# A change to a kernel

A Trainium2 kernel in raw Bass. Each change is traced through the code before it is run; then its result is given, and at the end why.

## The inputs

From the reference program:

~~~python
D_MODEL = 2048
BATCH = 1
SEQ = 256
DEPTH = 1
CHUNK = 64
MIX_WIDTH = D_MODEL
GMLP_WIDTH = MIX_WIDTH // 2
GMLP_GROUPS = 8
GMLP_GROUP_DIM = GMLP_WIDTH // GMLP_GROUPS
GMLP_BLOCK = 128
MLA_WIDTH = MIX_WIDTH - GMLP_WIDTH
MLA_HEADS = 8
QK_NOPE_DIM = 128
QK_ROPE_DIM = 64
V_HEAD_DIM = MLA_WIDTH // MLA_HEADS
Q_LORA_RANK = 512
KV_LORA_RANK = 256
QK_HEAD_DIM = QK_NOPE_DIM + QK_ROPE_DIM
D_FF = 4 * D_MODEL
ROPE_THETA = 10000.0
EPS = 1e-6
Q_BLOCK = 128
N_MOD = 6
IN_SPLITS = (GMLP_WIDTH, GMLP_WIDTH, Q_LORA_RANK, KV_LORA_RANK, QK_ROPE_DIM)
IN_PROJ = sum(IN_SPLITS)
kernel_name = "hybrid_gmlp_mla_sandwich_adaln_block"
_drawn_inputs = setup_inputs
def setup_inputs(seed: int = 0) -> dict:
    key = jax.random.key(seed)
    ks = jax.random.split(key, 24)
    f32 = jnp.float32
    L = DEPTH
    def nrm(k, shape, s):
        return jax.random.normal(k, shape, f32) * s
    def gain(k, n):
        return 1.0 + 0.05 * jax.random.normal(k, (L, n), f32)
    return {
        "x": jax.random.normal(ks[0], (BATCH, SEQ, D_MODEL), f32),
        "c": jax.random.normal(ks[1], (BATCH, D_MODEL), f32),
        "positions": jnp.broadcast_to(jnp.arange(SEQ, dtype=jnp.int32)[None, :], (BATCH, SEQ)),
        "w_ada": nrm(ks[2], (L, D_MODEL, N_MOD * D_MODEL), 0.5 * D_MODEL ** -0.5),
        "b_ada": nrm(ks[3], (L, N_MOD * D_MODEL), 0.02),
        "pre_norm1_g": gain(ks[4], D_MODEL),
        "w_in": nrm(ks[5], (L, D_MODEL, IN_PROJ), D_MODEL ** -0.5),
        "ln_v_g": gain(ks[6], GMLP_WIDTH),
        "ln_v_b": nrm(ks[7], (L, GMLP_WIDTH), 0.02),
        "w_s": nrm(ks[8], (L, GMLP_GROUPS, GMLP_BLOCK, GMLP_BLOCK), 0.5 * GMLP_BLOCK ** -0.5),
        "b_s": 1.0 + 0.05 * jax.random.normal(ks[9], (L, GMLP_GROUPS, GMLP_BLOCK), f32),
        "q_norm_g": gain(ks[10], Q_LORA_RANK),
        "w_q_b": nrm(ks[11], (L, Q_LORA_RANK, MLA_HEADS * QK_HEAD_DIM), Q_LORA_RANK ** -0.5),
        "kv_norm_g": gain(ks[12], KV_LORA_RANK),
        "w_kv_b": nrm(ks[13], (L, KV_LORA_RANK, MLA_HEADS * (QK_NOPE_DIM + V_HEAD_DIM)), KV_LORA_RANK ** -0.5),
        "grp_norm_a_g": gain(ks[14], GMLP_WIDTH),
        "grp_norm_b_g": gain(ks[15], MLA_WIDTH),
        "w_o": nrm(ks[16], (L, MIX_WIDTH, D_MODEL), MIX_WIDTH ** -0.5),
        "post_norm1_g": gain(ks[17], D_MODEL),
        "pre_norm2_g": gain(ks[18], D_MODEL),
        "w_ff1": nrm(ks[19], (L, D_MODEL, D_FF), D_MODEL ** -0.5),
        "w_ff2": nrm(ks[20], (L, D_FF, D_MODEL), D_FF ** -0.5),
        "post_norm2_g": gain(ks[21], D_MODEL),
    }
def setup_inputs(seed=0):
    import zlib
    import numpy as np
    out = dict(_drawn_inputs(seed))
    spreads = {}
    factors = {'pre_norm1_g': 4.306,
     'ln_v_g': 32.022,
     'ln_v_b': 171.533,
     'b_s': 29.183,
     'q_norm_g': 8.0,
     'kv_norm_g': 5.636,
     'grp_norm_a_g': 5.523,
     'grp_norm_b_g': 5.557,
     'post_norm1_g': 3.896,
     'pre_norm2_g': 3.614,
     'post_norm2_g': 3.985}
    for name, (base, spread) in spreads.items():
        noise = np.random.default_rng([zlib.crc32(name.encode()), seed]).standard_normal(out[name].shape)
        drawn = base * np.exp(spread * noise) if base else spread * noise
        out[name] = __import__('jax').numpy.asarray(drawn.astype(out[name].dtype))
    for name, factor in factors.items():
        out[name] = (out[name] * factor).astype(out[name].dtype)
    return out
~~~

## The kernel

This version passes the check below. Parts that the changes do not touch are left out, as marked.

~~~python
import concourse.bass as bass
from concourse import mybir
from contextlib import ExitStack
P = 128
SEQ = 256
D = 2048
KT = D // P
CHUNK = 64
GW = 1024
GROUPS = 8
HEADS = 8
NOPE, ROPE, VD = 128, 64, 128
QL, KVL = 512, 256
QHD = NOPE + ROPE
DFF = 8192
FT = DFF // P
EPS = 1e-6
NEG = -1e30
ROPE_THETA = 10000.0
UNIT = 2048
RING = 4
COLS = {}
# ... lines 23 to 27 left out
NCOLS = _at
C_IDENT, C_SWAP, C_FREQ, NCONST = 0, 128, 256, 257
TWO_PI = (6.28125, 0.0019350051879882812, 3.0199159819504e-07)
ROUND = 12582912.0
PI = 3.1415925
NORMS = {"x": 8, "kv": 1, "q": 2, "a": 4, "m": 4, "y": 8, "x1": 8, "f": 8}
FOLDED = ("y", "f")
NORM_NUMBER = {_name: _i for _i, _name in enumerate(NORMS)}
CHUNKS = ([("x", _j) for _j in range(8)] + [("kv", 0), ("q", 0), ("q", 1), ("m", 0), ("m", 1), ("m", 2)]
          + [("a", _j) for _j in range(4)] + [("m", 3)]
          + [(_name, _j) for _name in ("y", "x1", "f") for _j in range(8)])
W_ROPE = KT
W_U = W_ROPE + 1
W_O = W_U + 8
W_F1A = W_O + 16
W_F1 = W_F1A + KT
TILES_A = 12
TURNS = (FT - TILES_A) // 4
W_F2 = W_F1 + 4 * TURNS
ITEMS = ([("in", k) for k in range(KT)] + [("rope", 0), ("u", 0), ("u", 1), ("kvb", 0), ("kvb", 1)]
         + [("qb", i) for i in range(4)] + [("u", i) for i in range(2, 8)] + [("wo", i) for i in range(16)]
         + [("f1", k) for k in range(KT)])
ADA_AFTER = {("in", 12): 1, ("in", 13): 1, ("in", 14): 1, ("in", 15): 2, ("rope", 0): 1, ("u", 0): 1, ("u", 1): 1,
# ... lines 51 to 53 left out
LATE_AFTER = {("wo", 7 + i): (i,) for i in range(8)}
LATE_AFTER.update({("wo", 15): (8, 9, 10), ("f1", 1): (11, 12), ("f1", 2): (13,), ("f1", 3): (14,), ("f1", 4): (15,)})
LATE_COUNT = 16
LATE_SUM = 5
STREAM = []
ADA_UNITS = {}
# ... lines 60 to 66 left out
ADA_COUNT = _at
RING_NUMBER = {_item: _i for _i, _item in enumerate(STREAM)}
N_FF1 = len(STREAM)
N_FF2 = N_FF1 + 4 * TURNS
ADA_HALVES = [(2 * D, 32), (2 * D + 1024, 40), (4 * D, 64), (3 * D, 48)]
LATE_HALVES = [(4 * D + 1024, 72), (3 * D + 1024, 56)]
G2_AFTER = (9, 12, 15)
CONV_AFTER = {6: 3}
SPLIT_NUMBER = {"in": 0, "rope": W_ROPE, "u": W_U, "wo": W_O, "f1": W_F1A}
SPLIT_ITEMS = {SPLIT_NUMBER[_kind] + _i: (_kind, _i) for _kind, _i in ITEMS if _kind in SPLIT_NUMBER}
def block_kernel(nc, A, out):
    f32, f32r, i32 = mybir.dt.float32, mybir.dt.float32r, mybir.dt.int32
    ALU = mybir.AluOpType
    ACT = mybir.ActivationFunctionType
    AX = mybir.AxisListType
# ... lines 82 to 84 left out
    with ctx:
        def sb(name, shape, dt=f32):
            return ctx.enter_context(nc.sbuf_tensor(name, shape, dt))
        def sem(name):
            return ctx.enter_context(nc.semaphore(name))
# ... lines 90 to 104 left out
        gate1 = sb("gate1", [P, KT])
        gate2 = sb("gate2", [P, KT])
        cosT = sb("cosT", [P, SEQ])
        sinT = sb("sinT", [P, SEQ])
        std = sb("std", [P, SEQ])
        R = sb("R", [P, SEQ])
# ... lines 111 to 122 left out
        ps = ctx.enter_context(nc.psum_tensor("ps", [P, 8, 512], f32))
# ... lines 124 to 129 left out
        def region(lo, n):
            return big[:, lo:lo + n]
# ... lines 132 to 150 left out
        y_t = y_all.rearrange("p (t n) -> p t n", n=SEQ)
        f_t = region(0, 4096).rearrange("p (t n) -> p t n", n=SEQ)
        h1 = big
        small_in = sem("small_in")
# ... lines 155 to 173 left out
        mod_sum = sem("mod_sum")
        mod_read = sem("mod_read")
        act32_ready = sem("act32_ready")
        ahi_ready = sem("ahi_ready")
        alo_ready = sem("alo_ready")
        sq_ready = sem("sq_ready")
        sq_folded = sem("sq_folded")
        sq_used = sem("sq_used")
        std_ready = sem("std_ready")
        inv_ready = sem("inv_ready")
        ang_ready = sem("ang_ready")
        trig_ready = sem("trig_ready")
        lat_ready = sem("lat_ready")
        vgelu_ready = sem("vgelu_ready")
        vstat_ready = sem("vstat_ready")
        vstd_ready = sem("vstd_ready")
        vnorm_ready = sem("vnorm_ready")
        latn_ready = sem("latn_ready")
        rope_raw = sem("rope_raw")
        proj_ready = sem("proj_ready")
        proj_out = sem("proj_out")
        b3_ready = sem("b3_ready")
        b3_read = sem("b3_read")
        pe_rot = sem("pe_rot")
        u_out = sem("u_out")
        s_ready = sem("s_ready")
        nb_ready = sem("nb_ready")
        exp_ready = sem("exp_ready")
        p_ready = sem("p_ready")
        pt_ready = sem("pt_ready")
        pt_out = sem("pt_out")
        pv_ready = sem("pv_ready")
        m_out = sem("m_out")
        gelu_u = sem("gelu_u")
        gm_ready = sem("gm_ready")
        gm_out = sem("gm_out")
        y_half = sem("y_half")
        y_out = sem("y_out")
        gate_ready = sem("gate_ready")
        x1_ready = sem("x1_ready")
        z_ready = sem("z_ready")
        relu_ready = sem("relu_ready")
        h1_ready = sem("h1_ready")
        g2_sum = sem("g2_sum")
        g2_ready = sem("g2_ready")
        f_ready = sem("f_ready")
        f_out = sem("f_out")
        o_ready = sem("o_ready")
        act_step = sem("act_step")
        dve_step = sem("dve_step")
        G2_BASE = ADA_COUNT + LATE_COUNT
        H1_DONE = TILES_A // 2 + 2 * TURNS
        def col(name, t=0, n=1):
            return cols[:, COLS[name][0] + t:COLS[name][0] + t + n]
        def consumer(n):
            if n >= N_FF1:
                return lo_ready, W_F1 + n - N_FF1 + 1
            kind, i = STREAM[n]
            if kind == "ada":
                return ada_used, i + 1
            if kind == "late":
                return ada_used, ADA_COUNT + i + 1
            if kind == "kvb":
                return proj_ready, 6 * (i + 1)
            if kind == "qb":
                return proj_ready, 12 + 3 * (i + 1)
            return lo_ready, SPLIT_NUMBER[kind] + i + 1
        def arrivals(n):
            return 16 * (n // RING + 1)
        def arrived(eng, n):
            eng.wait_ge(raw_in[n % RING], arrivals(n))
        block = ctx.enter_context(nc.Block())
        @block.sync
        def _(sp):
            def load_ada(q, r):
                for part in range(2):
                    if q:
                        if r == 0:
                            sp.wait_ge(ada_pe_used, q)
                        else:
                            sp.wait_ge(acc_step, 24 * (q - 1) + 8 * r - 1 + part)
                    c0 = (1 - part) * D + q * 512
                    sp.dma_start(ada_ring[:, 2 * r + part, :].rearrange("p (k c) -> p k c", c=512),
                                 w_ada[r * 512:(r + 1) * 512, c0:c0 + 512].rearrange("(k p) c -> p k c", p=P)
                                 ).then_inc(ada_in[2 * r + part], 16)
            def slot_free(n):
                if n >= RING:
                    sp.wait_ge(*consumer(n - RING))
            load_ada(0, 0)
            sp.dma_start(xT[:, :, :], A["xT"].rearrange("(t p) n -> p t n", p=P)).then_inc(x_in, 16)
            for r in range(1, 4):
                load_ada(0, r)
            sp.wait_ge(trig_ready, 2)
            for n, (kind, i) in enumerate(STREAM):
                if kind == "in" and 2 <= i < 14:
# ... lines 269 to 277 left out
                elif kind in ("u", "wo"):
                    dst = slot.rearrange("p (k c) -> p k c", c=512)
                    r0, c0 = (i % 4) * 512, (i // 4) * 512
                    src = (w_in if kind == "u" else w_o)[r0:r0 + 512, c0:c0 + 512].rearrange("(k p) c -> p k c", p=P)
                elif kind == "kvb":
                    dst = slot.rearrange("p (k c) -> p k c", c=1024)
# ... lines 284 to 287 left out
                elif kind == "f1":
                    dst, src = slot[:, 0:TILES_A * P], w_ff1[i * P:(i + 1) * P, 0:TILES_A * P]
                else:
                    if kind == "ada":
                        c0, r0 = ADA_HALVES[i // 8][0], (i % 8) * 256
                    else:
                        c0, r0 = LATE_HALVES[i // 8][0], (i % 8) * 256
                    dst = slot.rearrange("p (k c) -> p k c", c=1024)
                    src = w_ada[r0:r0 + 256, c0:c0 + 1024].rearrange("(k p) c -> p k c", p=P)
                sp.dma_start(dst, src).then_inc(raw_in[n % RING], 16)
            def load_ff1(i, j, after):
                sp.wait_ge(*after)
                s = (N_FF1 + j) % RING
                c0 = i * 1024 + (TILES_A * P + (j // 4) * 512)
                r0 = (j % 4) * 512
                sp.dma_start(raw[:, s, :].rearrange("p (k c) -> p k c", c=512),
                             w_ff1[r0:r0 + 512, bass.ds(c0, 512)].rearrange("(k p) c -> p k c", p=P)
                             ).then_inc(raw_in[s], 16)
# ... lines 306 to 314 left out
            def load_ff2(i, j, n):
                sp.wait_ge(lo_ready, n)
                s = (N_FF2 + j) % RING
                sp.dma_start(raw[:, s, :], w_ff2[bass.ds(i * 512 + j * P, P), :]).then_inc(raw_in[s], 16)
# ... lines 319 to 327 left out
        def _(pool):
            nc.gpsimd.memset(ones[:, :], 1.0).then_inc(consts_ready, 1)
            nc.gpsimd.memset(eps[:, :], EPS).then_inc(consts_ready, 1)
            pool.wait_ge(consts_ready, 2)
            pool.wait_ge(gm_in, 32)
            nc.gpsimd.memset(wsT.rearrange("p (g i) -> p g i", i=P)[CHUNK:P, :, 0:CHUNK], 0.0).then_inc(ws_masked, 1)
            pool.wait_ge(ws_masked, 1)
            pool.wait_ge(late_sum, 1)
            nc.gpsimd.memset(acc[:, :, :], 0.0).then_inc(acc_cleared, 1)
            pool.wait_ge(gm_out, 8)
            pool.dma_start(ada_g2[:, :], w_ada[0:P, 5 * D:6 * D]).then_inc(g2_in, 16)
            with pool.Fori(1, KT) as row:
                pool.wait_ge(ada_used, row + G2_BASE)
                pool.dma_start(ada_g2[:, :], w_ada[bass.ds(row * P, P), 5 * D:6 * D]).then_inc(g2_in, 16)
        @block.scalar
        def _(act):
            steps = [0]
            def link(ins):
                steps[0] += 1
                ins.then_inc(act_step, 1)
                act.wait_ge(act_step, steps[0])
# ... lines 349 to 355 left out
            def split_hi(w):
                n = RING_NUMBER[SPLIT_ITEMS[w]] if w < W_F1 else N_FF1 + w - W_F1
                arrived(act, n)
                if w >= 2:
                    act.wait_ge(w_used, w - 1)
                src, dst = raw[:, n % RING, :], w_hi[:, w % 2, :]
                if w < KT or w >= W_F1A and w < W_F1:
                    width = 1792 if w < KT else TILES_A * P
                    src, dst = src[:, 0:width], dst[:, 0:width]
                elif w == W_ROPE:
                    for r in range(2):
                        ins = nc.scalar.activation(
                            dst.rearrange("p (k r c) -> p k r c", r=2, c=64)[:, :, r, :],
                            src[:, 0:1024].rearrange("p (k c) -> p k c", c=64), ACT.Copy)
                    ins.then_inc(hi_ready, 1)
                    return
                nc.scalar.activation(dst, src, ACT.Copy).then_inc(hi_ready, 1)
            def act_hi(n, slot, shift=None):
                act.wait_ge(act32_ready, n + 1)
                if shift is None:
                    ins = nc.scalar.activation(a_hi[:, slot, :], h32[:, n % 2, :], ACT.Copy)
                else:
                    ins = nc.scalar.activation(a_hi[:, slot, :], h32[:, n % 2, :], ACT.Identity,
                                               bias=mods[:, shift + slot:shift + slot + 1])
                ins.then_inc(ahi_ready, 1)
            def squares(name, j, src):
                g = CHUNKS.index((name, j))
                if g >= 2:
                    act.wait_ge(sq_used, g - 1)
                dst = sqb[:, g % 2, :]
                if len(src.shape) == 3:
                    dst = dst.rearrange("p (t n) -> p t n", t=2)
                nc.scalar.activation(dst, src, ACT.Square).then_inc(sq_ready, 1)
            def make_std(name, width, src):
                i = NORM_NUMBER[name]
                act.wait_ge(sq_used, CHUNKS.index((name, NORMS[name] - 1)) + 1)
                if i:
                    act.wait_ge(inv_ready, i)
                nc.scalar.activation(std[:, :], src, ACT.Sqrt, bias=eps[:, 0:1], scale=1.0 / width).then_inc(std_ready, 1)
            act.wait_ge(ang_ready, 1)
            nc.scalar.activation(sinT[:, :], rope_a[:, 0, :], ACT.Sin).then_inc(trig_ready, 1)
# ... lines 397 to 406 left out
            act.wait_ge(w_used, KT)
            nc.scalar.activation(kv_lat.rearrange("p t n -> p (t n)"), ps[:, 6, :], ACT.Copy).then_inc(lat_ready, 1)
            nc.scalar.activation(q_lat.rearrange("p t n -> p (t n)"), ps[:, 4:6, :].rearrange("p b n -> p (b n)"),
                                 ACT.Copy).then_inc(lat_ready, 1)
            act.wait_ge(lat_ready, 2)
            act.wait_ge(acc_step, 96)
# ... lines 413 to 418 left out
            act.wait_ge(w_used, W_ROPE + 1)
            nc.scalar.activation(k_pe, ps[:, 7, 0:SEQ], ACT.Copy).then_inc(rope_raw, 1)
            squares("q", 1, q_lat[:, 2:4, :].rearrange("p t n -> p (t n)"))
            make_std("kv", KVL, ps[:, 6, 0:SEQ])
# ... lines 423 to 426 left out
            def u_evac(q):
                act.wait_ge(w_used, W_U + 4 * q + 4)
                nc.scalar.activation(u_all[:, q * 1024:(q + 1) * 1024],
                                     ps[:, 4 + 2 * q:6 + 2 * q, :].rearrange("p b n -> p (b n)"), ACT.Copy).then_inc(u_out, 1)
            proj = [0]
            def proj_evac(dst, width):
                n = proj[0]
                act.wait_ge(proj_ready, n + 1)
                nc.scalar.activation(dst, ps[:, n % 3, 0:width], ACT.Copy).then_inc(proj_out, 1)
                proj[0] += 1
            for g in range(2):
# ... lines 438 to 449 left out
            def exps(h):
                act.wait_ge(nb_ready, h + 1)
                s = h % 2
                nc.scalar.activation(prob[:, s, 0:128], ps[:, 0, 0:128], ACT.Exp, bias=nb[:, 0:1],
                                     scale=float(QHD) ** -0.5, accum_out=rsum[:, 0:1]).then_inc(exp_ready, 1)
                nc.scalar.activation(prob[:, s, 128:384], ps[:, 0, 128:384], ACT.Exp, bias=nb[:, 1:2],
                                     scale=float(QHD) ** -0.5, accum_out=rsum[:, 1:2]).then_inc(exp_ready, 1)
            def pt_evac(h):
                act.wait_ge(pt_ready, h + 1)
                nc.scalar.activation(probT[:, h % 2, :], ps[:, 1, 0:384], ACT.Copy).then_inc(pt_out, 1)
            def m_evac(h):
                act.wait_ge(pv_ready, h + 1)
                if h == 0:
                    act.wait_ge(vnorm_ready, 2)
                nc.scalar.activation(m_t[:, h, :], ps[:, 2, 0:SEQ], ACT.Copy).then_inc(m_out, 1)
            for j in range(8):
                exps(j)
# ... lines 467 to 472 left out
                if j in (6, 7):
                    for c in ((0, 1) if j == 6 else (2,)):
                        act.wait_ge(m_out, 2 * c + 2)
                        squares("m", c, m_all[:, c * 512:(c + 1) * 512])
# ... lines 477 to 499 left out
            def y_bank(c):
                b = 4 + c % 4
                squares("y", c, ps[:, b, :])
                for t in range(2):
                    nc.scalar.activation(y_t[:, 2 * c + t, :], ps[:, b, t * SEQ:(t + 1) * SEQ], ACT.Copy,
                                         scale=gate1[:, 2 * c + t:2 * c + t + 1]).then_inc(y_out, 1)
            act.wait_ge(gate_ready, 1)
            for i in range(4, 16):
# ... lines 508 to 535 left out
            def relu2_bank(b):
                if b < TILES_A // 2 - 1:
                    act.wait_ge(z_ready, b + 1)
                else:
                    act.wait_ge(w_used, W_F1)
                nc.scalar.activation(sqb[:, b % 2, :], ps[:, b, :], ACT.Relu).then_inc(relu_ready, 1)
                act.wait_ge(relu_ready, b + 1)
                nc.scalar.activation(h1[:, b * 512:(b + 1) * 512], sqb[:, b % 2, :], ACT.Square).then_inc(h1_ready, 1)
# ... lines 544 to 549 left out
            def ff_hi(s_unit, arrived_at, used):
                s, w = s_unit
                act.wait_ge(raw_in[s], arrived_at)
                act.wait_ge(w_used, used)
                nc.scalar.activation(w_hi[:, w, :], raw[:, s, :], ACT.Copy).then_inc(hi_ready, 1)
            def slots(n0, w0, j):
                return (n0 + j) % RING, (w0 + j) % 2
            def relu2(i, n, b):
                if b == 0:
                    act.wait_ge(z_ready, i * 2 + (TILES_A // 2 + n))
                else:
                    act.wait_ge(w_used, i * 8 + (W_F1 + 4 * n + 4))
                nc.scalar.activation(sqb[:, b, :], ps[:, 2 * n + b, :], ACT.Relu).then_inc(relu_ready, 1)
                act.wait_ge(relu_ready, i * 4 + (TILES_A // 2 + 2 * n + b + 1))
                nc.scalar.activation(h1[:, bass.ds(i * 2048 + (TILES_A * SEQ + n * 1024 + b * 512), 512)],
                                     sqb[:, b, :], ACT.Square).then_inc(h1_ready, 1)
            def ff1_hi(i, j):
                ff_hi(slots(N_FF1, W_F1, j), i * 32 + arrivals(N_FF1 + j), i * 8 + (W_F1 + j - 1))
            with act.Fori(0, TURNS // 2) as i:
                for j in range(2, 10):
                    ff1_hi(i, j)
                    if j % 4 == 0:
                        relu2(i, j // 4 - 1, 0)
                    if j % 4 == 1:
                        relu2(i, j // 4 - 1, 1)
            def h_hi(i, j, used, done=H1_DONE):
                act.wait_ge(w_used, used)
                act.wait_ge(h1_ready, done)
                nc.scalar.activation(a_hi[:, j % 4, :], h1[:, bass.ds(i * 1024 + j * SEQ, SEQ)], ACT.Copy).then_inc(ahi_ready, 1)
            last = TURNS // 2
            for j in range(2, 5):
                ff1_hi(last, j)
            for j in range(2):
                h_hi(0, j, W_F2 - 3, done=1)
            relu2(last, 0, 0)
            ff1_hi(last, 5)
            relu2(last, 0, 1)
            with act.Fori(0, 15) as i:
                for j in range(2, 6):
                    h_hi(i, j, i * 4 + (W_F2 + j - 3))
                    ff_hi(slots(N_FF2, W_F2, j), i * 16 + arrivals(N_FF2 + j), i * 4 + (W_F2 + j - 1))
            for j in range(2, 4):
                h_hi(15, j, W_F2 + 60 + j - 3)
                ff_hi(slots(N_FF2, W_F2, 60 + j), arrivals(N_FF2 + 60 + j), W_F2 + 60 + j - 1)
            act.wait_ge(gate_ready, 2)
            for b in range(8):
                act.wait_ge(f_ready, b + 1)
                squares("f", b, ps[:, b, :])
                for t in range(2):
                    nc.scalar.activation(f_t[:, 2 * b + t, :], ps[:, b, t * SEQ:(t + 1) * SEQ], ACT.Copy,
                                         scale=gate2[:, 2 * b + t:2 * b + t + 1]).then_inc(f_out, 1)
            make_std("f", D, ps[:, 0, 0:SEQ])
        @block.vector
        def _(dve):
            steps = [0]
            def link(ins):
                steps[0] += 1
                ins.then_inc(dve_step, 1)
                dve.wait_ge(dve_step, steps[0])
            V = nc.vector
            dve.wait_ge(small_in, 48)
            ang, t0 = rope_a[:, 0, :], rope_a[:, 1, :]
            link(V.tensor_copy(ang, h32[:, 0, :].bitcast(i32)))
            link(V.tensor_scalar(ang, ang, freq, None, ALU.mult))
            for turns in (4096.0, 1.0):
                link(V.tensor_scalar(t0, ang, 1.0 / (turns * 6.283185307179586), ROUND, ALU.mult, ALU.add))
                link(V.tensor_scalar(t0, t0, ROUND, None, ALU.subtract))
                for piece in TWO_PI:
                    link(V.scalar_tensor_tensor(out=ang, in0=t0, scalar=-turns * piece, in1=ang,
                                                op0=ALU.mult, op1=ALU.add))
            link(V.tensor_scalar(ang, ang, PI, -PI, ALU.min, ALU.max))
            link(V.tensor_scalar(t0, ang, -1.0, None, ALU.mult))
            link(V.tensor_tensor(t0, t0, ang, ALU.min))
            V.tensor_scalar(t0, t0, 1.5707963267948966, None, ALU.add).then_inc(ang_ready, 1)
            def ada_rows(q, r):
                if q >= 2 and r == 1:
                    dve.wait_ge(mod_sum, q - 1)
                for k in range(4):
                    for part in range(2):
                        if k == 0:
                            dve.wait_ge(ada_in[2 * r + part], 16 * (q + 1))
                        step = 24 * q + 8 * (r - 1) + 2 * k + part
                        if step >= 2:
                            dve.wait_ge(acc_step, step - 1)
                        a = acc[:, q % 2, part * 512:(part + 1) * 512]
                        src = ada_ring[:, 2 * r + part, k * 512:(k + 1) * 512]
                        c = cs[:, 4 * r + k:4 * r + k + 1]
                        if r == 1 and k == 0:
                            V.tensor_scalar(a, src, c, None, ALU.mult).then_inc(acc_step, 1)
                        else:
                            V.scalar_tensor_tensor(out=a, in0=src, scalar=c, in1=a, op0=ALU.mult,
                                                   op1=ALU.add).then_inc(acc_step, 1)
            def fold(name, j):
                g = CHUNKS.index((name, j))
                dve.wait_ge(sq_ready, g + 1)
                V.tensor_tensor(sqb[:, g % 2, 0:SEQ], sqb[:, g % 2, 0:SEQ], sqb[:, g % 2, SEQ:2 * SEQ],
                                ALU.add).then_inc(sq_folded, 1)
            def make_inv(name):
                i = NORM_NUMBER[name]
                dve.wait_ge(std_ready, i + 1)
                V.reciprocal(R[:, :], std[:, :]).then_inc(inv_ready, 1)
                dve.wait_ge(inv_ready, i + 1)
            def act_lo(n, slot, shift=None):
                dve.wait_ge(ahi_ready, n + 1)
                lo, h, hi = a_lo[:, slot, :], h32[:, n % 2, :], a_hi[:, slot, :].bitcast(f32)
                if shift is None:
                    ins = V.tensor_tensor(lo, h, hi, ALU.subtract)
                else:
                    ins = V.scalar_tensor_tensor(out=lo, in0=h, scalar=mods[:, shift + slot:shift + slot + 1],
                                                 in1=hi, op0=ALU.add, op1=ALU.subtract)
                ins.then_inc(alo_ready, 1)
            def modulated(n, t, gain):
                if n >= 2:
                    dve.wait_ge(alo_ready, n - 1)
                V.scalar_tensor_tensor(out=h32[:, n % 2, :], in0=xT[:, t, :], scalar=gain[:, t:t + 1], in1=R[:, :],
                                       op0=ALU.mult, op1=ALU.mult).then_inc(act32_ready, 1)
            def split_lo(w):
                n = RING_NUMBER[SPLIT_ITEMS[w]] if w < W_F1 else N_FF1 + w - W_F1
                dve.wait_ge(hi_ready, w + 1)
                if w >= 2:
                    dve.wait_ge(w_used, w - 1)
                src, hi, lo = raw[:, n % RING, :], w_hi[:, w % 2, :].bitcast(f32), w_lo[:, w % 2, :]
                if w < KT or w >= W_F1A and w < W_F1:
                    width = 1792 if w < KT else TILES_A * P
                    src, hi, lo = src[:, 0:width], hi[:, 0:width], lo[:, 0:width]
                elif w == W_ROPE:
# ... lines 676 to 687 left out
            def modulation(q):
                dve.wait_ge(mod_sum, q + 1)
                t = 4 * q
                V.tensor_tensor(mods[:, 16 + t:20 + t], ps[:, 7, 0:4], col("b_ada", 16 + t, 4), ALU.add)
                V.tensor_tensor(mods[:, t:t + 4], ps[:, 7, 4:8], col("b_ada", t, 4), ALU.add).then_inc(mod_read, 1)
                dve.wait_ge(mod_read, q + 1)
                link(V.scalar_tensor_tensor(out=gain1[:, t:t + 4], in0=mods[:, 16 + t:20 + t], scalar=1.0,
                                            in1=col("pre1", t, 4), op0=ALU.add, op1=ALU.mult))
            def sum_rows(n, a, r, done, first, free):
                arrived(dve, n)
                if first:
                    dve.wait_ge(*free)
                for k in range(2):
                    src = raw[:, n % RING, k * 1024:(k + 1) * 1024]
                    c = cs[:, 2 * r + k:2 * r + k + 1]
                    if first and k == 0:
                        link(V.tensor_scalar(a, src, c, None, ALU.mult))
                    elif k == 0:
                        link(V.scalar_tensor_tensor(out=a, in0=src, scalar=c, in1=a, op0=ALU.mult, op1=ALU.add))
                    else:
                        V.scalar_tensor_tensor(out=a, in0=src, scalar=c, in1=a, op0=ALU.mult,
                                               op1=ALU.add).then_inc(ada_used, 1)
                        dve.wait_ge(ada_used, done)
            def ada_unit(i):
                hp, r = i // 8, i % 8
                sum_rows(RING_NUMBER["ada", i], acc[:, hp % 2, :], r, i + 1, r == 0, (mod_sum, 3 + hp) if hp < 2
                         else (b3_ready, CONV_B3[hp - 2] + 1))
            def late_unit(i):
                half, r = i // 8, i % 8
                sum_rows(RING_NUMBER["late", i], acc[:, half, :], r, ADA_COUNT + i + 1, r == 0, (b3_ready, CONV_B3[2 + half] + 1))
            def late_after(kind, i):
                for unit in LATE_AFTER.get((kind, i), ()):
                    late_unit(unit)
            def ada_after(kind, i):
                for unit in ADA_UNITS[kind, i]:
                    ada_unit(unit)
            def process(kind, i):
                if kind in SPLIT_NUMBER:
                    split_lo(SPLIT_NUMBER[kind] + i)
                ada_after(kind, i)
                late_after(kind, i)
# ... lines 729 to 737 left out
            def rotate(b3, dst):
                dve.wait_ge(b3_ready, b3 + 1)
                if b3:
                    dve.wait_ge(pe_rot, b3 - 1)
                V.tensor_tensor(rtmp, ps[:, 3, 0:SEQ], sinT[:, :], ALU.mult).then_inc(b3_read, 1)
                dve.wait_ge(b3_read, b3 + 1)
                link(V.tensor_tensor(dst, dst, cosT[:, :], ALU.mult))
                V.tensor_tensor(dst, dst, rtmp, ALU.add).then_inc(pe_rot, 1)
            def conv_read(hp):
                b3 = CONV_B3[hp]
                m0 = ADA_HALVES[hp][1]
                dve.wait_ge(b3_ready, b3 + 1)
                V.tensor_tensor(mods[:, m0:m0 + 8], ps[:, 3, 0:8], col("b_ada", m0, 8), ALU.add).then_inc(b3_read, 1)
                dve.wait_ge(b3_read, b3 + 1)
# ... lines 752 to 754 left out
            for t in range(2):
                V.scalar_tensor_tensor(out=kv_lat[:, t, :], in0=kv_lat[:, t, :], scalar=col("kvn", t), in1=R[:, :],
                                       op0=ALU.mult, op1=ALU.mult).then_inc(latn_ready, 1)
            dve.wait_ge(latn_ready, 2)
            make_inv("q")
            for t in range(4):
                V.scalar_tensor_tensor(out=q_lat[:, t, :], in0=q_lat[:, t, :], scalar=col("qn", t), in1=R[:, :],
                                       op0=ALU.mult, op1=ALU.mult).then_inc(latn_ready, 1)
            ada_after("u", 0)
            process("u", 1)
# ... lines 765 to 783 left out
            def row_max(h):
                dve.wait_ge(s_ready, h + 1)
                if h:
                    dve.wait_ge(exp_ready, 2 * h)
                V.memset(ps[0:64, 0, 64:128], NEG)
                link(V.memset(ps[0:64, 0, 320:384], NEG))
                V.reduce_max(mx[:, 0:1], ps[:, 0, 0:128], AX.X)
                link(V.reduce_max(mx[:, 1:2], ps[:, 0, 128:384], AX.X))
                V.tensor_scalar(nb[:, :], mx[:, :], -float(QHD) ** -0.5, None, ALU.mult).then_inc(nb_ready, 1)
            def normalise(h):
                dve.wait_ge(exp_ready, 2 * h + 2)
                link(V.reciprocal(rinv[:, :], rsum[:, :]))
                p = prob[:, h % 2, :]
                V.tensor_scalar(p[:, 0:128], p[:, 0:128], rinv[:, 0:1], None, ALU.mult)
                V.tensor_scalar(p[:, 128:384], p[:, 128:384], rinv[:, 1:2], None, ALU.mult).then_inc(p_ready, 1)
            def gate_u(g):
                t = h32[:, g % 2, :]
                if g >= 2:
                    dve.wait_ge(gm_out, g - 1)
                link(V.tensor_tensor(t.rearrange("p (n i) -> p n i", i=128),
                                     ps[:, 4 + g // 2, (g % 2) * 256:(g % 2) * 256 + 256].rearrange("p (n i) -> p n i", i=128),
                                     bs_rows[:, g * 128:(g + 1) * 128].rearrange("p (n i) -> p n i", n=1).to_broadcast([P, 2, 128]),
                                     ALU.add))
                V.tensor_tensor(u_t[:, g, :], t, u_t[:, g, :], ALU.mult).then_inc(gm_out, 1)
            def layer_norm(t):
                if t == 0:
                    dve.wait_ge(vstd_ready, 1)
                    link(V.reciprocal(vrs[:, :], vstd[:, :]))
                    dve.wait_ge(ln_in, 32)
                link(V.tensor_scalar(v_tok[:, t, :], v_tok[:, t, :], mv[:, t, 0:1], vrs[:, t:t + 1],
                                     ALU.subtract, ALU.mult))
                link(V.tensor_tensor(v_tok[:, t, :], v_tok[:, t, :], ln_rows[:, 0, :], ALU.mult))
                V.tensor_tensor(v_tok[:, t, :], v_tok[:, t, :], ln_rows[:, 1, :], ALU.add).then_inc(vnorm_ready, 1)
            for j in range(8):
# ... lines 818 to 834 left out
                if j == 1:
                    conv_read(1)
                    V.tensor_tensor(gate1[:, :], mods[:, 32:48], col("post1", 0, 16), ALU.mult).then_inc(gate_ready, 1)
                if j == 5:
                    conv_read(2)
# ... lines 840 to 845 left out
            def normed(first, after, src, gain):
                for t in range(first, after):
                    dve.wait_ge(alo_ready, 15 + t)
                    V.scalar_tensor_tensor(out=h32[:, t % 2, :], in0=src[:, t % 8, :], scalar=col(gain, t % 8),
                                           in1=R[:, :], op0=ALU.mult, op1=ALU.mult).then_inc(act32_ready, 1)
                    if t > first:
                        act_lo(15 + t, t - 1)
                act_lo(15 + after, after - 1)
# ... lines 854 to 870 left out
            def make_gain2(t):
                link(V.scalar_tensor_tensor(out=gain2[:, t:t + 8], in0=mods[:, 64 + t:72 + t], scalar=1.0,
                                            in1=col("pre2", t, 8), op0=ALU.add, op1=ALU.mult))
            make_gain2(0)
            def add_normed(part, j, done):
                y2, x2 = part[:, 2 * j:2 * j + 2, :], xT[:, 2 * j:2 * j + 2, :]
                link(V.tensor_tensor(y2, y2, R[:, :].rearrange("p (t n) -> p t n", t=1).to_broadcast([P, 2, SEQ]),
                                     ALU.mult))
                V.tensor_tensor(x2, x2, y2, ALU.add).then_inc(done, 1)
            fold("y", 6)
# ... lines 881 to 888 left out
            def operand_tiles(first, after):
                for t in range(first, after):
                    modulated(32 + t, t, gain2)
                    if t > first:
                        act_lo(31 + t, t - 1, shift=48)
                act_lo(31 + after, after - 1, shift=48)
# ... lines 895 to 913 left out
            def g2_rows(row):
                dve.wait_ge(g2_in, row * 16 + 16)
                V.scalar_tensor_tensor(out=acc_all, in0=ada_g2[:, :], scalar=cs[:, bass.ds(row, 1)], in1=acc_all,
                                       op0=ALU.mult, op1=ALU.add).then_inc(ada_used, 1)
                dve.wait_ge(ada_used, row + (G2_BASE + 1))
            for k in range(8, 16):
                split_lo(W_F1A + k)
                if k in G2_AFTER:
                    if k == G2_AFTER[0]:
                        dve.wait_ge(acc_cleared, 1)
                    g2_rows(G2_AFTER.index(k))
            split_lo(W_F1)
            split_lo(W_F1 + 1)
            def ff_lo(s_unit, hi, used):
                s, w = s_unit
                dve.wait_ge(hi_ready, hi)
                dve.wait_ge(w_used, used)
                V.tensor_tensor(w_lo[:, w, :], raw[:, s, :], w_hi[:, w, :].bitcast(f32), ALU.subtract).then_inc(lo_ready, 1)
            def slots(n0, w0, j):
                return (n0 + j) % RING, (w0 + j) % 2
            def ff1_lo(i, j):
                ff_lo(slots(N_FF1, W_F1, j), i * 8 + (W_F1 + j + 1), i * 8 + (W_F1 + j - 1))
            with dve.Fori(0, TURNS // 2) as i:
                for j in range(2, 10):
                    ff1_lo(i, j)
                    if j % 4 == 3:
                        g2_rows(i * 2 + (len(G2_AFTER) + j // 4))
            def h_lo(i, j, n):
                dve.wait_ge(ahi_ready, n)
                V.tensor_tensor(a_lo[:, j % 4, :], h1[:, bass.ds(i * 1024 + j * SEQ, SEQ)], a_hi[:, j % 4, :].bitcast(f32),
                                ALU.subtract).then_inc(alo_ready, 1)
            last = TURNS // 2
            g2_rows(15)
            for j in range(2, 5):
                ff1_lo(last, j)
            for j in range(2):
                h_lo(0, j, 49 + j)
            dve.wait_ge(g2_sum, 1)
            V.tensor_tensor(mods[:, 80:96], ps[:, 7, 0:16], col("b_ada", 80, 16), ALU.add).then_inc(g2_ready, 1)
            ff1_lo(last, 5)
            dve.wait_ge(g2_ready, 1)
            V.tensor_tensor(gate2[:, :], mods[:, 80:96], col("post2", 0, 16), ALU.mult).then_inc(gate_ready, 1)
            with dve.Fori(0, 15) as i:
                for j in range(2, 6):
                    h_lo(i, j, i * 4 + (49 + j))
                    ff_lo(slots(N_FF2, W_F2, j), i * 4 + (W_F2 + j + 1), i * 4 + (W_F2 + j - 1))
            for j in range(2, 4):
                h_lo(15, j, 48 + 60 + j + 1)
                ff_lo(slots(N_FF2, W_F2, 60 + j), W_F2 + 60 + j + 1, W_F2 + 60 + j - 1)
            for j in range(8):
                fold("f", j)
            make_inv("f")
            dve.wait_ge(f_out, 16)
            for j in range(8):
                add_normed(f_t, j, o_ready)
        @block.tensor
        def _(pe):
            mm = nc.tensor.matmul
            def add_squares(name, j, dst):
                g = CHUNKS.index((name, j))
                tiles = 2
                if name in FOLDED:
                    tiles = 1
                    pe.wait_ge(sq_folded, FOLDED.index(name) * 8 + j + 1)
                else:
                    pe.wait_ge(sq_ready, g + 1)
                for t in range(tiles):
                    ins = mm(dst, ones[:, :], sqb[:, g % 2, t * SEQ:(t + 1) * SEQ],
                             start=(j == 0 and t == 0), stop=(j == NORMS[name] - 1 and t == tiles - 1))
                ins.then_inc(sq_used, 1)
            def ada_products(q):
                if q:
                    pe.wait_ge(mod_read, q)
                for part in range(2):
                    pe.wait_ge(ada_in[part], 16 * (q + 1))
                    for t in range(4):
                        for k in range(4):
                            c = k * 512 + t * P
                            ins = mm(ps[:, 7, 4 * part + t:4 * part + t + 1], ada_ring[:, part, c:c + P], cs[:, k:k + 1],
                                     start=(part == 0 and t == 0 and k == 0), stop=False, skip_group_check=True)
                ins.then_inc(ada_pe_used, 1)
            def sum_ada(q):
                pe.wait_ge(acc_step, 24 * (q + 1))
                for f in range(8):
                    ins = mm(ps[:, 7, f:f + 1], acc[:, q % 2, f * P:(f + 1) * P], ones[:, 0:1],
                             start=False, stop=True, skip_group_check=True)
                ins.then_inc(mod_sum, 1)
            def three(dst, w, a, start, stop, stationary_weights=True):
                (wh, wl), (ah, al) = w, a
                for n, (x, y) in enumerate(((wh, ah), (wh, al), (wl, ah)) if stationary_weights else
                                           ((ah, wh), (ah, wl), (al, wh))):
                    ins = mm(dst, x, y, start=(start and n == 0), stop=(stop and n == 2), skip_group_check=True)
                return ins
            def in_rows(k):
                s = k % 2
                pe.wait_ge(lo_ready, k + 1)
                pe.wait_ge(alo_ready, k + 1)
                for t in range(2):
                    a = (a_hi[:, k, t * P:(t + 1) * P], a_lo[:, k, t * P:(t + 1) * P])
                    for n in range(2):
# ... lines 1014 to 1038 left out
            ins.then_inc(w_used, 1)
            def quad_unit(w_slot, quarter, bank, first_act=None, half_done=None):
                wh, wl = w_hi[:, w_slot, :], w_lo[:, w_slot, :]
                order = [(k, t) for k in range(4) for t in range(4)]
                if first_act is None:
                    order = [(k, t) for t in range(4) for k in range(4)]
                for k, t in order:
                    if first_act is not None and t == 0:
                        pe.wait_ge(alo_ready, first_act + k + 1)
                    c, tile = k * 512 + t * P, 4 * quarter + k
                    ins = three(ps[:, bank + t // 2, (t % 2) * SEQ:(t % 2 + 1) * SEQ], (wh[:, c:c + P], wl[:, c:c + P]),
                                (a_hi[:, tile, :], a_lo[:, tile, :]),
                                quarter == 0 and k == 0 and t % 2 == 0, quarter == 3 and k == 3)
                    if half_done is not None and quarter == 3 and (k, t) == (3, 1):
                        ins.then_inc(half_done, 1)
                ins.then_inc(w_used, 1)
            def u_unit(i):
                if i == 0:
                    pe.wait_ge(lat_ready, 2)
                if i == 4:
                    pe.wait_ge(rope_raw, 1)
                    pe.wait_ge(std_ready, 3)
                pe.wait_ge(lo_ready, W_U + i + 1)
                quad_unit((W_U + i) % 2, i % 4, 4 + 2 * (i // 4))
            b3 = [0]
            def take_b3():
                if b3[0]:
                    pe.wait_ge(b3_read, b3[0])
                b3[0] += 1
            def conv(hp):
                take_b3()
                pe.wait_ge(ada_used, 8 * (hp + 1))
                for f in range(8):
                    ins = mm(ps[:, 3, f:f + 1], acc[:, hp % 2, f * P:(f + 1) * P], ones[:, 0:1], start=True, stop=True)
                ins.then_inc(b3_ready, 1)
            def swap_halves(src, n):
                take_b3()
                if n is None:
                    pe.wait_ge(rope_raw, 1)
                else:
                    pe.wait_ge(proj_out, n)
                mm(ps[:, 3, 0:SEQ], swap, src, start=True, stop=True).then_inc(b3_ready, 1)
            proj = [0]
            def project(terms, width):
                n = proj[0]
                if n >= 3:
                    pe.wait_ge(proj_out, n - 2)
                dst = ps[:, n % 3, 0:width]
                for m, (x, y) in enumerate(terms):
                    ins = mm(dst, x, y, start=(m == 0), stop=(m == len(terms) - 1))
                ins.then_inc(proj_ready, 1)
                proj[0] += 1
                return ins
# ... lines 1092 to 1105 left out
            def qb_unit(i):
                n = RING_NUMBER["qb", i]
                arrived(pe, n)
                w = raw[:, n % RING, 0:1536].rearrange("p (k c) -> p k c", k=4)
                m = proj[0]
                pe.wait_ge(proj_out, m - 2)
                for k in range(4):
                    ins = mm(ps[:, m % 3, 0:SEQ], w[:, k, 2 * NOPE:2 * QHD], q_lat[:, k, :], start=(k == 0), stop=(k == 3))
                ins.then_inc(proj_ready, 1)
                proj[0] += 1
                for h in range(2):
                    project([(w[:, k, h * NOPE:(h + 1) * NOPE], q_lat[:, k, :]) for k in range(4)], SEQ)
# ... lines 1118 to 1126 left out
            kvb_unit(0)
            swap_halves(k_pe, None)
            kvb_unit(1)
            pe.wait_ge(latn_ready, 6)
# ... lines 1131 to 1139 left out
            def scores(h):
                r = (h % 2) * 64
                if h:
                    pe.wait_ge(exp_ready, 2 * h)
                else:
                    pe.wait_ge(proj_out, 24)
                pe.wait_ge(pe_rot, 2 + h // 2)
# ... lines 1147 to 1153 left out
            def transposes(h):
                pe.wait_ge(p_ready, h + 1)
                if h:
                    pe.wait_ge(pt_out, h)
                for b in range(3):
                    ins = nc.tensor.transpose(ps[:, 1, b * P:(b + 1) * P], prob[:, h % 2, b * P:(b + 1) * P], ident)
                ins.then_inc(pt_ready, 1)
            def values(h):
                pe.wait_ge(pt_out, h + 1)
                if h:
                    pe.wait_ge(m_out, h)
                pt = probT[:, h % 2, :]
                mm(ps[:, 2, 0:SEQ], v_att[:, 0, h * P:(h + 1) * P], pt[:, 0:256], start=True, stop=False,
                   skip_group_check=True)
                mm(ps[:, 2, P:SEQ], v_att[:, 1, h * P:(h + 1) * P], pt[:, 256:384], start=False, stop=True,
                   skip_group_check=True).then_inc(pv_ready, 1)
            def spatial(half):
                if half == 0:
                    pe.wait_ge(vnorm_ready, 2)
                    pe.wait_ge(ws_masked, 1)
                    pe.wait_ge(u_out, 1)
                else:
                    pe.wait_ge(u_out, 2)
                for g in range(4 * half, 4 * half + 4):
# ... lines 1178 to 1182 left out
            for j in range(8):
# ... lines 1184 to 1186 left out
                if j in (1, 5):
                    conv(1 if j == 1 else 2)
                if j == 6:
                    spatial(0)
# ... lines 1191 to 1204 left out
            for i in range(16):
# ... lines 1206 to 1212 left out
                pe.wait_ge(lo_ready, W_O + i + 1)
                quad_unit((W_O + i) % 2, i % 4, 4 + 2 * (q % 2), first_act=16 + 4 * i if i < 4 else None,
                          half_done=y_half if q == 3 else None)
                if i % 4 == 2 and q:
                    if q == 1:
# ... lines 1218 to 1247 left out
            def ff1_turn(n, w_done, relus):
                for j in range(4):
                    pe.wait_ge(lo_ready, w_done + (j + 1))
                    if j == 0:
                        pe.wait_ge(relu_ready, relus)
                    quad_unit((W_F1 + j) % 2, j, 2 * n, half_done=z_ready)
            for n in range(2):
                ff1_turn(n, W_F1 + 4 * n, 2 + 2 * n)
            with pe.Fori(1, TURNS // 2) as i:
                for n in range(2):
                    ff1_turn(n, i * 8 + (W_F1 + 4 * n), i * 4 + (4 + 2 * n))
            for j in range(4):
                if j == 3:
                    pe.wait_ge(ada_used, G2_BASE + 16)
                    for f in range(16):
                        ins = mm(ps[:, 7, f:f + 1], acc[:, f // 8, (f % 8) * P:(f % 8 + 1) * P], ones[:, 0:1],
                                 start=True, stop=True)
                    ins.then_inc(g2_sum, 1)
                pe.wait_ge(lo_ready, W_F2 - 4 + j + 1)
                if j == 0:
                    pe.wait_ge(relu_ready, H1_DONE - 4)
                quad_unit((W_F1 + j) % 2, j, 0, half_done=z_ready)
            def ff2_dst(d):
                return ps[:, d // 2, (d % 2) * SEQ:(d % 2 + 1) * SEQ]
            def ff2_part(w, j, d, first, last):
                return three(ff2_dst(d), (w_hi[:, w, d * P:(d + 1) * P], w_lo[:, w, d * P:(d + 1) * P]),
                             (a_hi[:, j, :], a_lo[:, j, :]), first and d % 2 == 0, last)
            def ff2_unit(j, w_wait, a_wait, first=False):
                w = (W_F2 + j) % 2
                pe.wait_ge(lo_ready, w_wait)
                pe.wait_ge(alo_ready, a_wait)
                for d in (*range(8, 16), *range(8)) if first else range(16):
                    if first and d == 14:
                        pe.wait_ge(g2_ready, 1)
                    if first and d == 0:
                        pe.wait_ge(relu_ready, H1_DONE)
                    ins = ff2_part(w, j, d, first, False)
                ins.then_inc(w_used, 1)
            for j in range(4):
                ff2_unit(j, W_F2 + j + 1, 48 + j + 1, first=(j == 0))
            with pe.Fori(1, 15) as i:
                for j in range(4):
                    ff2_unit(j, i * 4 + (W_F2 + j + 1), i * 4 + (48 + j + 1))
            for j in range(3):
                ff2_unit(j, W_F2 + 60 + j + 1, 48 + 60 + j + 1)
            pe.wait_ge(lo_ready, W_F2 + 64)
            pe.wait_ge(alo_ready, 48 + 64)
            for b in range(8):
                for d in (2 * b, 2 * b + 1):
                    ins = ff2_part((W_F2 + 3) % 2, 3, d, False, True)
                ins.then_inc(f_ready, 1)
                if b >= 4:
                    if b == 4:
                        pe.wait_ge(f_out, 2)
                    add_squares("f", b - 4, ps[:, 0, 0:SEQ])
            for j in range(4, 8):
                add_squares("f", j, ps[:, 0, 0:SEQ])
CONV_B3 = [1, 6, 7, 8]
_COLUMNS = [("c", "c"), ("b_ada", "b_ada"), ("pre1", "pre_norm1_g"), ("post1", "post_norm1_g"),
            ("pre2", "pre_norm2_g"), ("post2", "post_norm2_g"), ("qn", "q_norm_g"), ("kvn", "kv_norm_g"),
            ("ga", "grp_norm_a_g"), ("gb", "grp_norm_b_g")]
def kernel(**inputs):
    import numpy as np
    import concourse.bacc as bacc
    from concourse.bass_utils import run_bass_kernel_spmd
    a = {k: np.asarray(v) for k, v in inputs.items()}
    qb = a["w_q_b"][0].reshape(QL, HEADS // 2, 2, QHD)
    qb = np.concatenate([qb[..., :NOPE].reshape(QL, 4, 2 * NOPE), qb[..., NOPE:].reshape(QL, 4, 2 * ROPE)], axis=2)
    arrays = {
        "xT": np.ascontiguousarray(a["x"][0].T),
        "positions": a["positions"].reshape(1, SEQ),
        "cols": np.ascontiguousarray(np.concatenate([a[src].reshape(-1, P) for _, src in _COLUMNS], axis=0).T),
        "w_sT": np.ascontiguousarray(a["w_s"][0].transpose(2, 0, 1)).reshape(P, GROUPS * P),
        "b_s": a["b_s"].reshape(1, GROUPS * P),
        "ln_v_g": a["ln_v_g"].reshape(1, GW),
        "ln_v_b": a["ln_v_b"].reshape(1, GW),
        "w_ada": a["w_ada"][0], "w_in": a["w_in"][0], "w_q_b": np.ascontiguousarray(qb.reshape(QL, HEADS * QHD)), "w_kv_b": a["w_kv_b"][0],
        "w_o": a["w_o"][0], "w_ff1": a["w_ff1"][0], "w_ff2": a["w_ff2"][0],
    }
    consts = np.zeros((P, NCONST), np.float32)
    rows = np.arange(P)
    consts[rows, C_IDENT + rows] = 1.0
    consts[rows, C_SWAP + (rows ^ 32)] = 1.0
    f = np.float32(ROPE_THETA) ** (-np.arange(0, ROPE, 2, dtype=np.float32) / np.float32(ROPE))
    consts[:, C_FREQ] = np.where(rows % 64 < 32, -1.0, 1.0) * f[rows % 32]
    arrays["consts"] = consts
    nc = bacc.Bacc("TRN2", target_bir_lowering=False, num_devices=1)
    aps = {k: nc.dram_tensor("in_" + k, v.shape, mybir.dt.from_np(v.dtype), kind="ExternalInput").ap() for k, v in arrays.items()}
    out = nc.dram_tensor("outT", (D, SEQ), mybir.dt.float32, kind="ExternalOutput").ap()
    block_kernel(nc, aps, out)
    r = run_bass_kernel_spmd(nc, [{"in_" + k: v for k, v in arrays.items()}], core_ids=[0])
    return np.ascontiguousarray(r.results[0]["outT"].T).reshape(1, SEQ, D)
~~~

## The check

Each version is built for the chip and then run in the instruction-level simulator with its race detector on. The run must end, and the outputs must be finite and agree with the reference within bounds. A version can fail by a data race, a semaphore race, a deadlock, NaN or inf, wrong values, a read of memory that it has not written, or a refusal by the build. The simulator fills memory that was never written with NaN and refuses most reads of bytes that still belong to an earlier tile.

## Change 1, to the kernel above

~~~diff
--- before.py
+++ after.py
@@ -218,6 +218,7 @@
         g2_ready = sem("g2_ready")
         f_ready = sem("f_ready")
         f_out = sem("f_out")
+        f_scaled = sem("f_scaled")
         o_ready = sem("o_ready")
         act_step = sem("act_step")
         dve_step = sem("dve_step")
@@ -595,9 +596,8 @@
             for b in range(8):
                 act.wait_ge(f_ready, b + 1)
                 squares("f", b, ps[:, b, :])
-                for t in range(2):
-                    nc.scalar.activation(f_t[:, 2 * b + t, :], ps[:, b, t * SEQ:(t + 1) * SEQ], ACT.Copy,
-                                         scale=gate2[:, 2 * b + t:2 * b + t + 1]).then_inc(f_out, 1)
+                nc.scalar.activation(f_t[:, 2 * b, :], ps[:, b, 0:SEQ], ACT.Copy,
+                                     scale=gate2[:, 2 * b:2 * b + 1]).then_inc(f_out, 1)
             make_std("f", D, ps[:, 0, 0:SEQ])
         @block.vector
         def _(dve):
@@ -962,8 +962,11 @@
                 ff_lo(slots(N_FF2, W_F2, 60 + j), W_F2 + 60 + j + 1, W_F2 + 60 + j - 1)
             for j in range(8):
                 fold("f", j)
+                V.tensor_scalar(f_t[:, 2 * j + 1, :], ps[:, j, SEQ:2 * SEQ], gate2[:, 2 * j + 1:2 * j + 2], None,
+                                ALU.mult).then_inc(f_scaled, 1)
             make_inv("f")
-            dve.wait_ge(f_out, 16)
+            dve.wait_ge(f_out, 8)
+            dve.wait_ge(f_scaled, 8)
             for j in range(8):
                 add_normed(f_t, j, o_ready)
         @block.tensor
@@ -1298,7 +1301,8 @@
                 ins.then_inc(f_ready, 1)
                 if b >= 4:
                     if b == 4:
-                        pe.wait_ge(f_out, 2)
+                        pe.wait_ge(f_out, 1)
+                        pe.wait_ge(f_scaled, 1)
                     add_squares("f", b - 4, ps[:, 0, 0:SEQ])
             for j in range(4, 8):
                 add_squares("f", j, ps[:, 0, 0:SEQ])
~~~

### Trace

1. The diff, hunk by hunk.
 - Semaphores: `f_scaled = sem("f_scaled")` is new.
 - Scalar engine: the `for t in range(2)` loop over `f_t[:, 2 * b + t, :]` becomes one activation for tile 2b, reading `ps[:, b, 0:SEQ]` and gate2 column 2b, with one `f_out` increment.
 - Vector engine: after `fold("f", j)`, a new `V.tensor_scalar` writes `f_t[:, 2 * j + 1, :]` from `ps[:, j, SEQ:2 * SEQ]` and gate2 column 2j+1, and increments `f_scaled`. The final wait changes from `f_out` 16 to `f_out` 8 plus `f_scaled` 8.
 - Tensor engine: at b == 4 the wait `f_out` 2 becomes `f_out` 1 plus `f_scaled` 1.

2. Semaphore counts. `f_out` is incremented once per b by the scalar engine, 1 to 8. `f_scaled` is incremented once per j by the vector engine, 1 to 8. Each has a single producer that issues in FIFO order, and no decrement or clear is printed. The thresholds 8 and 8 are the totals. A wait for 1 can be met only by the first increment, b = 0 or j = 0. The counts fit.

3. Can the tail deadlock? First trips: the tensor engine finishes bank 0 and raises `f_ready` to 1, and continues through banks 1 to 3 with no new wait. The scalar engine runs `squares("f", 0, ...)`, raising `sq_ready`, then the copy of tile 0, `f_out` = 1. The vector engine passes `fold("f", 0)`, then its multiply, `f_scaled` = 1. At b = 4 the tensor engine has already issued bank 4 and waits for these two values, neither of which needs it again.
 In the middle, `squares("f", 2, ...)` waits for `sq_used` to cover f chunk 0. That comes from `add_squares("f", 0, ...)` at b = 4, which needs `sq_folded` for f chunk 0, that is FOLDED index 1, 8 + 0 + 1 = 9. The fold precedes the new multiply, so it is available.
 At the last trip, chunk 7 needs `sq_used` for chunk 5. The tensor engine supplies this in the final `for j in range(4, 8)` loop after fold 5, and fold 5 waits only on `sq_ready` for chunk 5. No cycle closes.

4. Is the new vector operand legal? `tensor_scalar` takes one PSUM tensor input, fp32, and a [P, 1] fp32 pointer from gate2 in SBUF; the output is fp32 SBUF. The start partition is 0 everywhere. Only one tensor input comes from PSUM, and the vector engine may read PSUM. Shape is [128, 256] on both sides. Legal.

5. Is gate2 written before its first vector read? The writer is `V.tensor_tensor(gate2[:, :], ...).then_inc(gate_ready, 1)`, on the vector engine itself. There is no direct vector wait on `gate_ready`. However, the scalar engine runs `act.wait_ge(gate_ready, 2)` before the first f squares, those squares raise `sq_ready`, and `dve.wait_ge(sq_ready, g + 1)` stands in `fold` ahead of the new read. The chain of waits orders it.

6. Is bank j complete before the vector engine reads its upper half? The last product into tiles 2j and 2j+1 carries `f_ready`; the scalar engine waits `f_ready` at j + 1, then its squares read all 512 columns and raise `sq_ready`; `fold` waits on that. The upper half is complete, and the squares read of this bank has also finished. Ordered.

7. Does writing `f_t` odd tiles overwrite live h1? `f_t` is `region(0, 4096)`, so tile 1 is big[256:512] and tile 15 is big[3840:4096]. These are the first sixteen h1 tiles, read by `h_hi` and `h_lo` long before the end of ff2. The vector engine's `dve.wait_ge(ahi_ready, n)` on later operands covers the scalar reads. Its own h1 reads are ordered by `alo_ready`, through the tensor engine's last wait `48 + 64`, `f_ready` and `sq_ready`. Nothing live is lost.

8. Does the squares sum overwrite bank 0 early? `add_squares("f", 0, ps[:, 0, 0:SEQ])` begins with start=True in bank 0. It waits for `f_out` 1, the scalar read of columns 0 to 255, and `f_scaled` 1, the vector read of columns 256 to 511. Both readers of bank 0 have finished. Later sums stay in bank 0, and readers are then on banks 1 to 7. This holds.

9. What of the two readers against each other? For b = j = 0, the scalar order is the squares of bank 0 (raising `sq_ready`), then at once
 `nc.scalar.activation(f_t[:, 2 * b, :], ps[:, b, 0:SEQ], ACT.Copy, ...)`.
 The vector order, released by that same `sq_ready`, is the fold over `sqb`, then `V.tensor_scalar(..., ps[:, j, SEQ:2 * SEQ], ...)`. The vector engine waits for no `f_out` before this read; its first wait on `f_out` comes after all eight trips. The scalar engine has no wait on `f_scaled` at all.
 Do the two accesses share a bank? Both name `ps[:, 0, ...]`, one 2 KiB bank of 512 fp32, on all 128 partitions. Columns are disjoint, but the Trainium skill's PSUM page says that a ScalarE read with a VectorE read in one bank and quadrant raises a collision, disjoint columns included, and that colliding readers mostly get wrong data; the guard must be by bank and quadrant, not by address. Nothing orders this pair.

10. Could timing keep them apart? By the skill's VectorE cost, a 256-element fp32 `tensor_tensor` takes (256 + 151) / 0.96, about 424 ns; a ScalarE activation with a pointer operand takes about 280 + 0.833 * 256, about 493 ns. Both start from the end of the same squares instruction, so the vector read begins near the tail of the scalar read, and semaphore latency shifts it later. An overlap is possible and not certain. A middle trip, j = 3, has the same pair on bank 3. At j = 7, bank 7 is alike. No wait separates them on any trip.

11. Did the replaced code have this pair? There, both halves of a bank were copied by the scalar engine in FIFO order, and the vector engine read only `sqb` and SBUF in this tail. The two-reader access is new here. The old wait for `f_out` 2, covering a half that the sums do not overwrite, shows that separation by bank was kept for the tensor engine.

12. Remaining readers. `add_normed` reads `f_t` tiles 2j and 2j+1 after `f_out` 8 and `f_scaled` 8, so both producers are covered. `make_std` reads bank 0 columns 0 to 255 after `sq_used` covers chunk 7, and the vector read of bank 0 has ended long before. R comes through `make_inv`, unchanged. The arithmetic is equal: a copy with scale gate2 and a multiply by gate2.

13. Weighing. Byte order, counts, values and liveness close. The one fault found is the unordered ScalarE and VectorE read of one PSUM bank and the same partitions. It concerns no overlapping bytes, so it is met only if the check treats read against read in a bank as a conflict; the skill states that the chip does. The forecast is a PSUM bank conflict, with real doubt whether the simulator raises it.

Verdict before the run: it fails with a data race (chance of passing: 42 in 100).

### Result

The version failed with a data race.

~~~text
PsumBankConflict: PSUM bank conflict (core 0): DVE READ(ps) and the earlier Activation READ(ps) both use PSUM bank 0, partitions 0-31, and nothing orders them: the earlier instruction is Activation instruction #485 and engine DVE is only synchronized with Activation instructions through #484.
Prior Instruction I-1309 : ACT Activation out=[dt.float32@big_set:[[16384, 128], [1, 256]]] in=[dt.float32@ps_set:[[4096, 128], [1, 256]], 0, dt.float32@gate2_set:[[16, 128], [1, 1]], 0] func=ActivationFunctionType.Copy  update:S[f_out]++1
Current Instruction I-2728 : DVE TensorScalarPtr out=[dt.float32@big_set+256:[[16384, 128], [1, 256]]] in=[dt.float32@ps_set+256:[[4096, 128], [1, 256]], dt.float32@gate2_set+1:[[16, 128], [1, 1]]] op0=AluOpType.mult reverse0=False op1=AluOpType.bypass reverse1=False apply_transpose=False is_tensor_scalar_addr=False is_scalar_tensor_tensor=False is_tensor_tensor_scan=False negate_second_output=False  update:S[f_scaled]++1
~~~

## Trying a fix

Step 9 found this pair: Activation #485 is the `f_t[:, 2 * b, :]` copy, the DVE instruction the new `tensor_scalar`, both on bank 0. DVE knows only #484, the squares. Each vector read needs its own bank's `f_out`, on all eight trips.

~~~diff
--- before.py
+++ after.py
@@ -963,4 +963,5 @@
             for j in range(8):
                 fold("f", j)
+                dve.wait_ge(f_out, j + 1)
                 V.tensor_scalar(f_t[:, 2 * j + 1, :], ps[:, j, SEQ:2 * SEQ], gate2[:, 2 * j + 1:2 * j + 2], None,
                                 ALU.mult).then_inc(f_scaled, 1)
~~~

The scalar engine raises `f_out` to j + 1 only with the copy of bank j, so both its reads of that bank precede the vector read. Copy j waits for nothing from this multiply, and `fold` still runs before the wait, so `sq_used` keeps advancing and no cycle forms. The tensor engine's writes to bank 0 already wait for `f_scaled` 1. A second hidden conflict remains a small risk. Chance of passing: 94 in 100.

The patched version passed the check.

The run confirms that no unordered pair is left under the check; nothing was run on a chip. The patch cures the fault. It gives up the overlap of the two engines within a bank; the multiply on bank j can still overlap scalar work on later banks.

The forecast's "both its reads of that bank" misses a third on bank 0: `make_std` reads it later, behind `sq_used`. The closing `dve.wait_ge(f_out, 8)` is now redundant but harmless.

## Why change 1 failed

The deciding rule is in the message and in the Trainium skill's PSUM page, which agree: reads by two engines in one bank and quadrant can collide unless something orders them. Before the change, one engine copied both halves of each bank after its own squares, so its program order kept these reads apart. A chip meets the fault when the two reads overlap in time, and colliding readers mostly get wrong data.

The trace in hindsight. Step 9 decided it. Steps 5 and 6 rightly showed `sq_ready` as the last ordering point.

Step 11 holds as well: the vector engine's read of `ps[:, 7, 0:16]` for `mods[:, 80:96]` lies before the f loop, so in the old loop the vector engine read no PSUM.

The result settles the doubt of step 13: the simulator does treat two unordered reads of one bank by two engines as a conflict. Step 10's timing was not needed, since the check asks for order, not overlap. The patched version supplies that order without changing which engine evacuates which half.

To carry over. When half of a PSUM bank's evacuation moves from one engine to another, check that some wait orders every pair of accesses by the two engines to that bank and quadrant, reads and disjoint columns included; a wait that covers only an earlier access to the bank is not enough.
